# A change to a kernel

A Trainium2 kernel in raw Bass. Each change is traced through the code before it is run; then its result is given, and at the end why.

## The inputs

From the reference program:

~~~python
D_MODEL = 1024
BATCH = 1
SEQ = 256
DEPTH = 1
RET_HEADS = 8
RET_HEAD_DIM = 128
RET_WIDTH = RET_HEADS * RET_HEAD_DIM
RET_CHUNK = 128
ROPE_BASE = 10000.0
GN_EPS = 1e-5
POOL_WINDOWS = (2, 4, 8, 16)
POOL_GROUPS = len(POOL_WINDOWS)
POOL_WIDTH = D_MODEL
POOL_GROUP = POOL_WIDTH // POOL_GROUPS
N_BRANCHES = 2
IN_WIDTH = 4 * RET_WIDTH + POOL_WIDTH + N_BRANCHES * D_MODEL
N_EXPERTS = 32
TOP_K = 4
D_FF = D_MODEL
SWIGLU_ALPHA = 1.702
SWIGLU_LIMIT = 7.0
EXPERT_BLOCK = 128
PLE_DIM = 256
RMS_EPS = 1e-6
kernel_name = "hybrid_retention_pool_moe_block"
_drawn_inputs = setup_inputs
def setup_inputs(seed: int = 0) -> dict:
    key = jax.random.key(seed)
    ks = jax.random.split(key, 24)
    f32 = jnp.float32
    nrm = lambda k, shape, scale: jax.random.normal(k, shape, f32) * scale
    L = DEPTH
    return {
        "x": nrm(ks[0], (BATCH, SEQ, D_MODEL), 1.0),
        "p": nrm(ks[1], (DEPTH, BATCH, SEQ, PLE_DIM), 1.0),
        "positions": jnp.broadcast_to(jnp.arange(SEQ, dtype=jnp.int32)[None], (BATCH, SEQ)),
        "g_mix_norm": 1.0 + nrm(ks[2], (L, D_MODEL), 0.05),
        "w_in": nrm(ks[3], (L, D_MODEL, IN_WIDTH), D_MODEL ** -0.5),
        "g_ret_norm": 1.0 + nrm(ks[4], (L, RET_WIDTH), 0.05),
        "w_pool": nrm(ks[5], (L, POOL_GROUPS, POOL_GROUP, POOL_GROUP), POOL_GROUP ** -0.5),
        "pool_scale": 1.0 + nrm(ks[6], (L, POOL_WIDTH), 0.05),
        "w_branch": nrm(ks[7], (L, N_BRANCHES, RET_WIDTH, D_MODEL), RET_WIDTH ** -0.5),
        "w_out": nrm(ks[8], (L, D_MODEL, D_MODEL), D_MODEL ** -0.5),
        "g_ffn_norm": 1.0 + nrm(ks[9], (L, D_MODEL), 0.05),
        "w_router": nrm(ks[10], (L, D_MODEL, N_EXPERTS), D_MODEL ** -0.5),
        "b_router": nrm(ks[11], (L, N_EXPERTS), 0.01),
        "w_gate_up": nrm(ks[12], (L, N_EXPERTS, D_MODEL, 2 * D_FF), D_MODEL ** -0.5),
        "b_gate_up": nrm(ks[13], (L, N_EXPERTS, 2 * D_FF), 0.01),
        "w_down": nrm(ks[14], (L, N_EXPERTS, D_FF, D_MODEL), D_FF ** -0.5),
        "b_down": nrm(ks[15], (L, N_EXPERTS, D_MODEL), 0.01),
        "g_ple_norm": 1.0 + nrm(ks[16], (L, D_MODEL), 0.05),
        "w_ple_gate": nrm(ks[17], (L, D_MODEL, D_MODEL), D_MODEL ** -0.5),
        "w_ple_proj": nrm(ks[18], (L, PLE_DIM, D_MODEL), PLE_DIM ** -0.5),
        "g_final": 1.0 + nrm(ks[19], (D_MODEL,), 0.05),
    }
def setup_inputs(seed=0):
    import zlib
    import numpy as np
    out = dict(_drawn_inputs(seed))
    spreads = {}
    factors = {'b_gate_up': 8.0, 'b_down': 8.0, 'g_ple_norm': 7.371}
    for name, (base, spread) in spreads.items():
        noise = np.random.default_rng([zlib.crc32(name.encode()), seed]).standard_normal(out[name].shape)
        drawn = base * np.exp(spread * noise) if base else spread * noise
        out[name] = __import__('jax').numpy.asarray(drawn.astype(out[name].dtype))
    for name, factor in factors.items():
        out[name] = (out[name] * factor).astype(out[name].dtype)
    return out
~~~

## The kernel

This version passes the check below. Parts that the changes do not touch are left out, as marked.

~~~python
from contextlib import ExitStack
import concourse.bass as bass
from concourse import mybir
F32 = mybir.dt.float32
F32R = mybir.dt.float32r
I32 = mybir.dt.int32
ALU = mybir.AluOpType
ACT = mybir.ActivationFunctionType
AX = mybir.AxisListType
P = 128
SEQ, D = 256, 1024
TILES = SEQ // P
KD = D // P
HEADS = 8
N_EXPERTS, TOP_K = 32, 4
WINDOWS = (2, 4, 8, 16)
BLOCK = 64
# ... lines 18 to 25 left out
N = 512
COLUMN_BLOCKS = [0, 1, 2, 3, 4, 5, 8, 9, 6, 7, 10, 11, 12, 13]
POOL_AFTER = 12
MIXER_SLOTS = 6
POOL_CHUNK = 2 * POOL_AFTER
BRANCH, OUT = len(COLUMN_BLOCKS), len(COLUMN_BLOCKS) + 4
MIXER_BLOCKS = OUT + 2
MIXER_CHUNKS = 2 * MIXER_BLOCKS + 1
PARTS = 4
# ... lines 35 to 41 stand in the diff
RING = (0, 1, 2, 4, 5, 3)
BIGS = len(RING)
FINE_RING = (0, 1, 2, 3, 4, 5, 8, 9, 10, 11, 6, 7)
EXTRAS = 6
ALL_USED = FINE + (PAIRS - 1) * PER_PAIR
PLE_BLOCK = MIXER_BLOCKS
def chunk_of(piece):
    c = piece // 2
# ... lines 50 to 55 left out
ONES = TRI + P
IOTA = ONES + P
# ... lines 58 to 65 stand in the diff
    def __init__(self, sem, tag):
# ... lines 67 to 73 stand in the diff
        self.act_ready = sem(tag + "_act_ready")
        self.act_xposed = sem(tag + "_act_xposed")
        self.actT_ready = sem(tag + "_actT_ready")
        self.os_ready = sem(tag + "_os_ready")
        self.sw_ready = sem(tag + "_sw_ready")
        self.swt_done = sem(tag + "_swt_done")
        self.st_ready = sem(tag + "_st_ready")
# ... lines 81 to 84 left out
        self.order = sem(tag + "_order")
# ... lines 86 to 90 left out
        self.start, self.per_turn, self.before = self.n, per_turn, self.n
# ... lines 92 to 97 left out
def build(nc, t):
    ctx = ExitStack()
    with ctx:
        def sem(name):
            return ctx.enter_context(nc.semaphore(name))
        def sb(name, shape, over=None, before=0):
            views = []
            if over:
                with ExitStack() as freed:
                    if before:
                        freed.enter_context(nc.sbuf_tensor(name + "_before", [P, before], F32))
                    for n, part in over:
                        views.append(freed.enter_context(nc.sbuf_tensor(n, part, F32R)))
            return [ctx.enter_context(nc.sbuf_tensor(name, shape, F32))] + views
        ring, w_split = sb("ring", [P, SLOTS, SLOT], (("w_split", [P, PIECES, 2, PIECE]),), MIXER_SLOTS * SLOT)
        x, = sb("x", [P, TILES, D])
        transposed = [P, KD, SEQ]
        xn, over_xn = sb("xn", [P, TILES, D], (("over_xn", transposed),))
        hT, over_hT = sb("hT", transposed, (("over_hT", transposed),))
        B = [sb(f"B{i}", [P, 2048], ((f"over_B{i}", transposed),)) for i in range(9)]
        over_B2, over_B3, over_B4, over_B5 = (B[i][1] for i in (2, 3, 4, 5))
        B = [buffers[0] for buffers in B]
# ... lines 120 to 125 stand in the diff
        mergedT_parts = (over_B5, over_xn)
        ps = ctx.enter_context(nc.psum_tensor("ps", [P, 8, N], F32))
        ident = const[:, IDENT:IDENT + P]
        tri = const[:, TRI:TRI + P]
        ones = const[:, ONES:ONES + P]
        def rows(buf, width=D):
# ... lines 132 to 149 left out
        hg_rows = B[6][0:KD // 2, 3 * P:5 * P]
# ... lines 151 to 154 left out
        nsin = B[8][:, 4 * P:5 * P].rearrange("p (t f) -> p t f", t=TILES)
# ... lines 156 to 163 stand in the diff
        onehot, weighted = (B[3][:, i:i + SEQ].rearrange("p (t s) -> p t s", t=TILES) for i in (256, 512))
        p_in = B[3][:, 768:1280].rearrange("p (t n) -> p t n", t=TILES)
        pT = B[3][:, 1280:1792].rearrange("p (c s) -> p c s", c=2)
        EP = N_EXPERTS + 2
        at = [0]
        def piece(n):
            at[0] += n
            return B[4][:, at[0] - n:at[0]]
# ... lines 172 to 174 left out
        logit = piece(TILES * 36).rearrange("p (t e) -> p t e", t=TILES)
        marked = piece(TILES * 36).rearrange("p (t e) -> p t e", t=TILES)
        top = piece(TILES * 8).rearrange("p (t e) -> p t e", t=TILES)
        mask = piece(TILES * N_EXPERTS).rearrange("p (t e) -> p t e", t=TILES)
        mask_flat = mask.rearrange("p t e -> p (t e)")
        expo = piece(TILES * N_EXPERTS).rearrange("p (t e) -> p t e", t=TILES)
        counts = piece(N_EXPERTS)[0:1, :].bitcast(I32)
# ... lines 182 to 189 stand in the diff
        ple = rows(B[7])
        b_down = B[8][0:N_EXPERTS, 0:D]
        g_final = B[8][:, D:2 * D]
        result = rows(B[0])
        ple_gate = B[1][:, :].rearrange("p (h t n) -> p h t n", h=2, t=TILES)
        pos, ss, rstd, neg, tot = (small[:, 2 * i:2 * i + 2] for i in range(5))
        ss_half = small[:, 10:10 + 2 * TILES].rearrange("p (n t) -> p n t", n=2)
# ... lines 197 to 202 stand in the diff
        extra_loaded = [sem(f"extra_loaded{i}") for i in range(EXTRAS)]
# ... lines 204 to 206 left out
        hT_hi, ypT_hi, yrT_hi, mT_hi = map(sem, ("hT_hi", "ypT_hi", "yrT_hi", "mT_hi"))
        pool_projected = sem("pool_projected")
        pos_cast, vec_psum, vecs_read = map(sem, ("pos_cast", "vec_psum", "vecs_read"))
        angles_ready, sin_ready = sem("angles_ready"), sem("sin_ready")
        ss_ready, xn_ready, xT_psum, hT_ready = map(sem, ("ss_ready", "xn_ready", "xT_psum", "hT_ready"))
        hT_first, logitT_psum, logitT_ready = map(sem, ("hT_first", "logitT_psum", "logitT_ready"))
        gate_first_tile, half_squares, scaled = map(sem, ("gate_first_tile", "half_squares", "scaled"))
# ... lines 214 to 216 left out
        rotated, qkT_psum, qkT_ready, kz_ready = map(sem, ("rotated", "qkT_psum", "qkT_ready", "kz_ready"))
        ret_psum, scores_ready, kv_ready, ret_read = map(sem, ("ret_psum", "scores_ready", "kv_ready", "ret_read"))
        square_in, squared, sig_g = sem("square_in"), sem("squared"), sem("sig_g")
        pool_psum, mixT_ready, ypT_ready = map(sem, ("pool_psum", "mixT_ready", "ypT_ready"))
        yret_ready, yrT_psum, yrT_ready = map(sem, ("yret_ready", "yrT_psum", "yrT_ready"))
        branch_read, mT_psum, mT_ready, x_ready = map(sem, ("branch_read", "mT_psum", "mT_ready", "x_ready"))
        logits_psum, exp_in, exp_ready = map(sem, ("logits_psum", "exp_in", "exp_ready"))
        mask_ready, comb_ready, route_psum, route_ready = map(sem, ("mask_ready", "comb_ready", "route_psum", "route_ready"))
        bias_psum, bias_read, ple_read = map(sem, ("bias_psum", "bias_read", "ple_read"))
        pT_psum, pT_ready, ple_psum = sem("pT_psum"), sem("pT_ready"), sem("ple_psum")
        gate_sig, out_ready = sem("gate_sig"), sem("out_ready")
        first = ExpertSemaphores(sem, "first")
        more = ExpertSemaphores(sem, "more")
# ... lines 230 to 302 left out
        left_body = {n: sem(f"left_body_{n}") for n in ("sp", "pe", "act", "dve")}
        def more_pairs(name, eng, body, skipped, before=None):
# ... lines 305 to 321 left out
        def _(sp):
            def load(c, src, k):
                if c >= MIXER_SLOTS:
                    former = c - MIXER_SLOTS
                    if former == POOL_CHUNK:
                        sp.wait_ge(pool_projected, 4)
                    else:
                        sp.wait_ge(lo_ready, 2 * (former - (former > POOL_CHUNK)) + 2)
                dst = ring[:, c % MIXER_SLOTS, :].rearrange("p (k n) -> p k n", k=k)
                sp.dma_start(dst, src).then_inc(mixer_loaded[c % MIXER_SLOTS], 16)
            for i in range(TILES):
                sp.dma_start(x[:, i, :], t["x"][0, i * P:(i + 1) * P, :]).then_inc(x_loaded[i], 16)
            for i, g in enumerate((t["g_mix_norm"], t["g_ret_norm"], t["pool_scale"], t["g_ffn_norm"], t["g_ple_norm"])):
                sp.dma_start(vec_rows[KD * i:KD * (i + 1), :], g[0].rearrange("(k p) -> k p", p=P)).then_inc(vec_loaded, 16)
            sp.dma_start(hg_rows, t["g_ffn_norm"][0].rearrange("(m q) -> m q", q=2 * P)).then_inc(vec_loaded, 16)
            sp.dma_start(pos_int, t["positions"][0].rearrange("(i p) -> i p", p=P)).then_inc(vec_loaded, 16)
# ... lines 338 to 357 left out
            def load_fine(f):
# ... lines 359 to 366 left out
                sp.dma_start(fine_slot(f), w).then_inc(fine_signal(f), 16)
            def load_big(s, q, e):
# ... lines 369 to 374 left out
                sp.dma_start(big_slot(q), w).then_inc(s.loaded[RING[q % BIGS]], 16)
            def load_early(f):
                former = MIXER_CHUNKS - 1 - (MIXER_CHUNKS - 1 - f) % MIXER_SLOTS
                sp.wait_ge(lo_ready, 2 * (former - 1) + 2)
                load_fine(f)
            def load_after_piece(f):
                piece = PARTS * MIXER_BLOCKS - 1 - (PARTS * MIXER_BLOCKS - 1 - (fine_unit(f) - MIXER_SLOTS)) % PIECES
                sp.wait_ge(piece_used, piece + 1)
                load_fine(f)
            load_early(5)
            sp.wait_ge(piece_used, PARTS * (BRANCH + 3))
# ... lines 386 to 388 left out
            sp.wait_ge(branch_read, 3)
            load_fine(16)
# ... lines 391 to 398 stand in the diff
            load_early(4)
# ... lines 400 to 402 left out
            sp.wait_ge(logitT_psum, 1)
            load_fine(14)
            for q in range(3):
                sp.wait_ge(used, 2 * q + 2)
                load_big(first, q, 2 + q % 2)
            for f in range(SLOTS + EXTRAS, FINE):
                sp.wait_ge(used, f - SLOTS - EXTRAS + 7)
                load_fine(f)
            for q in range(3, BIGS):
                sp.wait_ge(used, SLOTS + EXTRAS + 2 * (q - 3) + 2)
                load_big(first, q, 2 + q % 2)
            for q in range(BIGS, PER_PAIR):
                sp.wait_ge(used, FINE + q - BIGS + 1)
                load_big(first, q, 2 + q % 2)
            with sp.Fori(2, PAIRS) as pair:
                for q in range(PER_PAIR):
                    sp.wait_ge(used, PER_PAIR * pair + q + FINE - PER_PAIR - BIGS + 1)
                    load_big(first, q, 2 * pair + q % 2)
            def body(j, e, low):
                for q in range(PER_PAIR):
                    if q >= BIGS:
                        sp.wait_ge(more.chunk_used, PER_PAIR * j + q - BIGS + 1)
                    load_big(more, q, e)
                sp.wait_ge(more.pair_done, j + 1)
            def skipped():
                for s in range(BIGS):
                    sp.sem_inc(more.loaded[s], 32)
            sp.wait_ge(route_ready, 1)
            more_pairs("sp", sp, body, skipped, before=(used, ALL_USED))
            w_gate = t["w_ple_gate"][0].rearrange("(k p) n -> p k n", p=P)
            for n in range(2):
                for half in range(2):
                    at = 2 * n + half
                    sp.wait_ge(used, ALL_USED - BIGS + at // 2 + 1)
                    sp.dma_start(ring[:, at, :].rearrange("p (k n) -> p k n", k=4),
                                 w_gate[:, 4 * half:4 * half + 4, n * N:(n + 1) * N]).then_inc(mixer_loaded[at], 16)
            for i in range(TILES):
                sp.wait_ge(scaled, i + 1)
                sp.wait_ge(out_ready, i + 1)
                sp.dma_start(t["y"][0, i * P:(i + 1) * P, :], result[:, i, :]).then_inc(stored, 16)
            sp.wait_ge(stored, 16 * TILES)
        @block.tensor
        def _(pe):
            def mm(out, lhsT, rhs, start, stop):
                return pe.matmul(out, lhsT, rhs, start=start, stop=stop, skip_group_check=True)
# ... lines 448 to 470 left out
            def project(block, parts, n_bank, ready=None):
                for part in range(PARTS):
                    if ready:
                        pe.wait_ge(*ready(part))
                    pe.wait_ge(lo_ready, PARTS * block + part + 1)
                    products(PARTS * block + part, part, 0, parts, n_bank)
                    products(PARTS * block + part, part, 1, parts, n_bank).then_inc(piece_used, 1)
            def project_by_tile(block, parts, n_bank, first_done):
                for part in range(PARTS):
                    pe.wait_ge(lo_ready, PARTS * block + part + 1)
                    last = products(PARTS * block + part, part, 0, parts, n_bank)
# ... lines 482 to 491 stand in the diff
            for j in range(2):
                transpose_bank(x, 4 + j, j, xT_psum)
            pe.wait_ge(vec_loaded, 16 * 7)
            pe.transpose(ps[:, 0, 0:5 * KD], vec_rows, ident[0:5 * KD, 0:5 * KD])
            for j in range(2):
                pe.transpose(ps[:, 0, 48 + 4 * j:52 + 4 * j], hg_rows[:, j::2], ident[0:KD // 2, 0:KD // 2])
# ... lines 498 to 592 left out
            for unit in range(4):
# ... lines 594 to 597 left out
                if unit == 0:
                    pe.wait_ge(ypT_ready, KD)
# ... lines 600 to 603 left out
            for turn in range(4):
                half, n = turn // 2, turn % 2
                for which in range(2):
                    part, piece = 2 * half + which, PARTS * OUT + 2 * turn + which
                    pe.wait_ge(mT_ready, part + 1)
                    pe.wait_ge(lo_ready, piece + 1)
                    products(piece, part, 0, mergedT_parts, 2 * n)
                    products(piece, part, 1, mergedT_parts, 2 * n).then_inc(piece_used, 1)
# ... lines 612 to 620 left out
            pe.wait_ge(router_loaded, 32)
            for c in range(KD):
                if c < 4:
                    pe.wait_ge(hT_first, c + 1)
                if c >= 4 and c % 2 == 0:
                    pe.wait_ge(hT_ready, KD + c // 2 - 1)
                last = mm(ps[0:N_EXPERTS, 0, 0:SEQ], w_router[:, c, :], hT[:, c, :], c == 0, c == KD - 1)
            last.then_inc(logitT_psum, 1)
            pe.wait_ge(logitT_ready, 1)
            for i in range(TILES):
# ... lines 631 to 641 stand in the diff
                    for i in range(TILES):
                        for b in range(2):
                            k = 4 * b + c
                            last = mm(ps[:, 6 + b, c * P:(c + 1) * P],
# ... lines 646 to 655 left out
            def gate_up(s, pair):
                per = blocks_of(s, pair, False)
                for c in range(KD):
                    if c % 4 == 0:
                        pe.wait_ge(s.hg_ready, 2 * pair + 1 + c // 4)
# ... lines 661 to 664 left out
            def act_to_width(s, pair):
                for half in range(2):
                    pe.wait_ge(s.act_ready, 2 * pair + half + 1)
# ... lines 668 to 670 left out
            def down(s, pair, bank=4):
                per = blocks_of(s, pair, True)
                for c in range(KD):
                    if c % 4 == 0:
                        pe.wait_ge(s.actT_ready, 2 * pair + 1 + c // 4)
# ... lines 676 to 685 left out
            def scatter(s, pair):
                pe.wait_ge(s.st_ready, pair + 1)
                pe.wait_ge(s.os_ready, pair + 1)
                for i in range(4):
                    n, tile = i // 2, i % 2
# ... lines 691 to 697 stand in the diff
                    for i in range(TILES):
                        last = pe.transpose(ps[:, 4, c * SEQ + i * P:c * SEQ + (i + 1) * P],
                                            p_in[:, i, c * P:(c + 1) * P], ident)
                last.then_inc(pT_psum, 1)
# ... lines 702 to 709 stand in the diff
                    last.then_inc(ple_psum, 1)
            def route_rest():
                pe.wait_ge(comb_ready, 1)
                pe.wait_ge(first.hg_ready, 2 * (REST_PAIR + 2))
                for i in range(TILES):
                    pe.transpose(ps[0:N_EXPERTS, 7, i * P:(i + 1) * P], comb[:, i, 0:N_EXPERTS], ident)
                for i in range(TILES):
                    last = mm(ps[0:1, 7, SEQ:SEQ + N_EXPERTS], ones[:, 0:1], mask[:, i, :], i == 0, i == TILES - 1)
# ... lines 718 to 729 stand in the diff
                gate_up(first, pair)
                if not is_first:
                    scatter(first, pair - 1)
                    scatter_weights(first, pair)
                    act_to_width(first, pair)
                    if not is_last:
                        pe.wait_ge(first.acc_done, 4 * pair - 2)
                        gather(first, pair + 1)
                else:
                    gather(first, 1)
                    scatter_weights(first, 0)
                    act_to_width(first, 0)
                if is_last:
                    pe.wait_ge(first.acc_done, 4 * pair - 2)
# ... lines 744 to 758 stand in the diff
                pair_steps(pair)
            pair_steps(PAIRS - 1, is_last=True)
            pe.wait_ge(first.acc_done, 4 * (PAIRS - 1))
            scatter(first, PAIRS - 1)
            def body(j, e, low):
                pe.wait_ge(first.acc_done, 4 * PAIRS)
                gather(more, j)
# ... lines 766 to 771 left out
                pe.wait_ge(more.pair_done, j + 1)
# ... lines 773 to 785 left out
            def step(ins):
                own[0] += 1
                ins.then_inc(mean_square, 1)
                pool.wait_ge(mean_square, own[0])
# ... lines 790 to 805 left out
        def _(act_eng):
            e = act_eng
            e.dma_start(const[:, 0:EARLY], t["const"][:, 0:EARLY]).then_inc(early_loaded, 16)
            split = [0]
            def split_hi(end):
                for p in range(split[0], end):
# ... lines 812 to 815 left out
                    nc.scalar.copy(w_split[:, p % PIECES, 0, :], piece_of(p)).then_inc(hi_ready, 1)
# ... lines 817 to 825 left out
            split_hi(1)
# ... lines 827 to 832 stand in the diff
                if i:
# ... lines 834 to 838 left out
            def copies_qk(n):
                for j in range(4):
                    e.wait_ge(qkT_psum, 4 * n + j + 1)
                    nc.scalar.copy((qT, kT)[n][:, 2 * j:2 * j + 2, :], bank_cols(4 + j, 2)).then_inc(qkT_ready, 1)
# ... lines 843 to 849 left out
            def read_kv(g):
                e.wait_ge(ret_psum, 5 * g + 3)
                nc.scalar.copy(kv, ps[:, 6, :]).then_inc(kv_ready, 1)
            for j in range(4):
# ... lines 854 to 859 stand in the diff
            e.wait_ge(rotated, 8)
# ... lines 861 to 863 left out
            def silu_block(j):
                n = j % 2
                split_hi(ahead(j))
                e.wait_ge(piece_used, PARTS * (j + 1))
# ... lines 868 to 873 stand in the diff
            silu_block(9)
# ... lines 875 to 877 left out
            read_block(10, gates[0], ACT.Sigmoid)
# ... lines 879 to 884 stand in the diff
            high(ypoolT_parts, pool_projected, 0, G_POOL, ypT_hi)
# ... lines 886 to 888 left out
            for j in range(4):
                split_hi(ahead(BRANCH + 2) if j < 2 else ahead(OUT))
# ... lines 891 to 902 stand in the diff
                nc.scalar.activation(hT[:, c, :], ps[:, 4 + c // 2, (c % 2) * SEQ:(c % 2 + 1) * SEQ], ACT.Copy,
# ... lines 904 to 915 left out
            def sigmoid(s, pair):
                e.wait_ge(s.gate_ready, pair + 1)
                nc.scalar.activation(sig, gate, ACT.Sigmoid, scale=ALPHA).then_inc(s.sig_ready, 1)
            def read_actT(s, pair):
                for half in range(2):
                    e.wait_ge(s.act_xposed, 2 * pair + half + 1)
                    nc.scalar.copy(B[2][:, half * N:(half + 1) * N], ps[:, half, :]).then_inc(s.actT_ready, 1)
            def read_down(s, pair, bank=4):
# ... lines 924 to 957 stand in the diff
            split_hi(PARTS * PLE_BLOCK + PARTS)
# ... lines 959 to 992 left out
        def _(dve):
            ve = nc.vector
            counts_of = {}
            order = [vec_order]
            def step(ins, s=None):
                s = s or order[0]
                c = counts_of.setdefault(id(s), Count())
                ins.then_inc(s, 1)
                c.n += 1
                dve.wait_ge(s, c.value())
# ... lines 1003 to 1011 left out
            def post(ins, s):
# ... lines 1013 to 1055 left out
            for j in range(4):
# ... lines 1057 to 1059 left out
                for i in range(TILES):
                    src = heads4(ps[:, 2 * n + i, :])
                    step(ve.tensor_tensor(rot_a.rearrange("p (h f) -> p h f", f=64),
                                          ps[:, 2 * n + i, :].rearrange("p (h f) -> p h f", f=64),
                                          per_head(cos[:, i, :], 8), ALU.mult))
                    step(ve.tensor_tensor(heads4(rot_b)[:, :, 0, :], src[:, :, 1, :], per_head(nsin[:, i, :], 4), ALU.mult))
                    step(ve.tensor_tensor(heads4(rot_b)[:, :, 1, :], src[:, :, 0, :], per_head(sin[:, i, :], 4), ALU.mult), read_dve)
                    step(ve.tensor_tensor(dst[:, i, n * N:(n + 1) * N], rot_a, rot_b, ALU.add), rotated)
# ... lines 1068 to 1073 stand in the diff
            def decay_scores(g):
                for c in range(TILES):
                    dve.wait_ge(ret_psum, 5 * g + c + 1)
                    step(ve.tensor_tensor(scoresT[:, c, 0:N], ps[:, 4 + c, :],
                                          const[:, DMAT + g * N:DMAT + (g + 1) * N], ALU.mult), scores_ready)
            def read_ret(g):
# ... lines 1080 to 1082 left out
                step(ve.tensor_tensor(cross.rearrange("p (h f) -> p h f", f=P), bank_cols(7, 4),
                                      across(const[:, XI + 4 * g:XI + 4 * g + 4], P), ALU.mult))
                step(ve.tensor_tensor(ret[:, 1, g * N:(g + 1) * N], cross, ps[:, 5, :], ALU.add), ret_read)
            def silu(j):
                n = j % 2
                for i in range(TILES):
# ... lines 1089 to 1094 stand in the diff
            read_ret(0)
# ... lines 1096 to 1117 left out
            for unit in range(4):
# ... lines 1119 to 1132 left out
                if unit >= 2:
                    for j in (2 * unit - 4, 2 * unit - 3):
                        dve.wait_ge(mT_hi, j + 1)
                        post(ve.tensor_tensor(mergedT_parts[1][:, 2 * j:2 * j + 2, :], bank_cols(4 + j, 2),
                                              mergedT_parts[0][:, 2 * j:2 * j + 2, :].bitcast(F32), ALU.subtract), mT_ready)
# ... lines 1138 to 1142 left out
            for j in range(2, 4):
# ... lines 1144 to 1149 stand in the diff
            dve.wait_ge(logitT_psum, 1)
            step(ve.tensor_copy(logitT, ps[0:N_EXPERTS, 0, 0:SEQ]), logitT_ready)
            dve.wait_ge(rstd_ready, 3)
            dve.wait_ge(logits_psum, 1)
            for i in range(TILES):
                step(ve.scalar_tensor_tensor(logit[:, i, 0:N_EXPERTS], ps[:, 6, i * N_EXPERTS:(i + 1) * N_EXPERTS],
                                             rstd[:, i:i + 1], b_router, ALU.mult, ALU.add))
# ... lines 1157 to 1173 left out
            def read_route():
                dve.wait_ge(route_psum, 2)
                step(ve.tensor_copy(combT, ps[0:N_EXPERTS, 7, 0:SEQ]))
                step(ve.tensor_copy(count_f, ps[0:1, 7, SEQ:SEQ + N_EXPERTS]))
                step(ve.tensor_copy(counts, count_f))
                step(ve.tensor_reduce(count_top_f, count_f, AX.X, ALU.max))
                step(ve.tensor_copy(count_top, count_top_f), route_ready)
# ... lines 1181 to 1205 left out
            def activate(s, pair):
                step(ve.scalar_tensor_tensor(up, up, 1.0, gate, ALU.add, ALU.mult))
                dve.wait_ge(s.sig_ready, pair + 1)
                for half in range(2):
                    columns = slice(half * N, (half + 1) * N)
                    step(ve.tensor_tensor(gate[:, columns], up[:, columns], sig[:, columns], ALU.mult), s.act_ready)
            def read_weights(s, pair):
                dve.wait_ge(s.swt_done, pair + 1)
                step(ve.tensor_copy(scatterT, ps[:, 2, 0:SEQ]), s.st_ready)
            def accumulate(s, pair):
                for i in range(4):
                    dve.wait_ge(s.scattered, 4 * pair + i + 1)
# ... lines 1218 to 1240 stand in the diff
                        z = x[:, tile, n * N:(n + 1) * N]
                        step(ve.tensor_tensor(z, z, ps[:, SUM_BANKS[i], :], ALU.add), bias_read)
            make_onehot(first, (0, 1))
            softmax()
            read_gather(first, 0)
# ... lines 1246 to 1252 stand in the diff
                    for s, n in turn.items():
                        own(s).enter(pair - begin, n)
# ... lines 1255 to 1261 stand in the diff
            accumulate(first, PAIRS - 1)
            more_turn = per_turn(more, more.order)
# ... lines 1264 to 1269 stand in the diff
                clamp(more, j)
                activate(more, j)
                read_weights(more, j)
                accumulate(more, j)
                dve.sem_inc(more.pair_done, 1)
                for s, n in more_turn.items():
                    assert own(s).n == n, (s, own(s).n, n)
            def skipped():
                for s, n in more_turn.items():
                    dve.sem_inc(s, n)
                dve.sem_inc(more.pair_done, 1)
# ... lines 1281 to 1305 left out
def constants():
# ... lines 1307 to 1313 left out
    c[:, IOTA:DMAT] = np.arange(1, DMAT - IOTA + 1)
    scale = float(P) ** -0.5
    log_gamma = np.log1p(-np.exp2(-5.0 - np.arange(HEADS)))
    for h in range(HEADS):
        d = r[None, :] - r[:, None]
        c[:, DMAT + h * P:DMAT + (h + 1) * P] = np.where(d >= 0, np.exp(log_gamma[h] * np.maximum(d, 0)) * scale, 0)
# ... lines 1320 to 1326 stand in the diff
        m = ((lag >= 0) & (lag < w)) / np.minimum(pos + 1, w)[None, :] - np.eye(SEQ)
        at = POOLM + 3 * P * i
        c[:, at:at + P], c[:, at + P:at + 2 * P], c[:, at + 2 * P:at + 3 * P] = m[:P, :P], m[:P, P:], m[P:, P:]
    return c
_INS = ["x", "p", "positions", "g_mix_norm", "w_in", "g_ret_norm", "w_pool", "pool_scale", "w_branch", "w_out",
        "g_ffn_norm", "w_router", "b_router", "w_gate_up", "b_gate_up", "w_down", "b_down", "g_ple_norm",
        "w_ple_gate", "w_ple_proj", "g_final"]
def kernel(**inputs):
# ... lines 1335 to 1341 stand in the diff
               for n, a in arrays.items()}
    tensors["y"] = nc.dram_tensor("out_y", (1, SEQ, D), F32, kind="ExternalOutput").ap()
    build(nc, tensors)
    return run_bass_kernel_spmd(nc, [arrays], core_ids=[0]).results[0]["out_y"]
~~~

## The check

Each version is built for the chip and then run in the instruction-level simulator with its race detector on. The run must end, and the outputs must be finite and agree with the reference within bounds. A version can fail by a data race, a semaphore race, a deadlock, NaN or inf, wrong values, a read of memory that it has not written, or a refusal by the build. The simulator fills memory that was never written with NaN and refuses most reads of bytes that still belong to an earlier tile.

## Change 1, to the kernel above

~~~diff
--- before.py
+++ after.py
@@ -35,7 +35,7 @@
 PIECE = 2 * N
 PIECES = 6
 PAIRS = N_EXPERTS // 2
-REST_PAIR = PAIRS // 2
+EMBED_PAIR, REST_PAIR = PAIRS // 4, PAIRS // 2
 BIG = 2 * SLOT
 FINE_UP, FINE = 2 * KD, 3 * KD
 BIG_UP, PER_PAIR = KD, KD + KD // 2
@@ -58,8 +58,8 @@
 DMAT = IOTA + BLOCKS_MAX * BLOCK + BLOCK
 ZETA = DMAT + HEADS * P
 XI = ZETA + HEADS
-SEL = XI + HEADS
-POOLM = SEL + P
+EYE = XI + HEADS
+POOLM = EYE + N_EXPERTS
 N_CONST = POOLM + 3 * len(WINDOWS) * P
 G_MIX, G_RET, G_POOL, G_FFN, G_PLE, G_HG = (KD * i for i in range(6))
 class ExpertSemaphores:
@@ -67,7 +67,7 @@
         self.onehot_ready = sem(tag + "_onehot_ready")
         self.gathered = sem(tag + "_gathered")
         self.hg_ready = sem(tag + "_hg_ready")
-        self.bias_loaded = sem(tag + "_bias_loaded")
+        self.sel_ready = sem(tag + "_sel_ready")
         self.gate_ready = sem(tag + "_gate_ready")
         self.up_read = sem(tag + "_up_read")
         self.sig_ready = sem(tag + "_sig_ready")
@@ -120,6 +120,9 @@
         const, = sb("const", [P, N_CONST])
         vecs, = sb("vecs", [P, 6 * KD])
         small, = sb("small", [P, 64])
+        router, = sb("router", [P, (KD + 1) * N_EXPERTS])
+        bias_split = ctx.enter_context(nc.sbuf_tensor("bias_split", [P, 2 * D], F32R))
+        sel = ctx.enter_context(nc.sbuf_tensor("sel", [P, P], F32R))
         hT_parts = (over_hT, over_xn)
         ypoolT_parts = (over_B4, over_B2)
         yretT_parts = (over_B3, over_hT)
@@ -156,8 +159,9 @@
         scratch = B[8][:, D:2 * D]
         hg = B[0][:, 0:D].rearrange("p (k s) -> p k s", k=KD)
         gate, up, sig = B[0][:, D:2 * D], B[1][:, 0:D], B[1][:, D:2 * D]
-        bias_rows = B[5][0:2, :]
-        bias_rows_first = B[0][0:2, :]
+        bias_raw = B[5][0:2 * N_EXPERTS, :]
+        bias_all = bias_split[0:2 * N_EXPERTS, :]
+        bias_lo = bias_split[N_EXPERTS:2 * N_EXPERTS, :]
         actT = B[2][:, 0:D].rearrange("p (k s) -> p k s", k=KD)
         slot_rows = B[2][:, D:2 * D]
         scatterT = B[3][:, 0:SEQ]
@@ -182,8 +186,8 @@
         count_f = piece(N_EXPERTS)[0:1, :]
         count_top = piece(1)[0:1, :].bitcast(I32)
         count_top_f = piece(1)[0:1, :]
-        w_router = piece(KD * N_EXPERTS).rearrange("p (k e) -> p k e", k=KD)
-        b_router = piece(N_EXPERTS)
+        w_router = router[:, 0:KD * N_EXPERTS].rearrange("p (k e) -> p k e", k=KD)
+        b_router = router[:, KD * N_EXPERTS:]
         logitT = piece(SEQ)[0:N_EXPERTS, :]
         assert at[0] <= 2048
         w_proj = B[6][:, :].rearrange("p (c n) -> p c n", c=2)
@@ -197,6 +201,7 @@
         mean, var, exponent = (small[:, i:i + 16] for i in (16, 32, 48))
         x_loaded = [sem(f"x_loaded{i}") for i in range(TILES)]
         vec_loaded, early_loaded, const_loaded = map(sem, ("vec_loaded", "early_loaded", "const_loaded"))
+        bias_loaded, bias_hi, bias_ready = map(sem, ("bias_loaded", "bias_hi", "bias_ready"))
         router_loaded, late_loaded = sem("router_loaded"), sem("late_loaded")
         p_loaded, proj_loaded, stored = map(sem, ("p_loaded", "proj_loaded", "stored"))
         vec_order = sem("vec_order")
@@ -391,8 +396,6 @@
             load_early(2)
             load_early(3)
             sp.wait_ge(branch_read, 4)
-            for row in range(2):
-                sp.dma_start(bias_rows_first[row:row + 1, :], t["b_gate_up"][0, row:row + 1, :]).then_inc(first.bias_loaded, 16)
             load_fine(17)
             sp.wait_ge(mT_psum, 4)
             load_fine(13)
@@ -482,10 +485,10 @@
                 last.then_inc(first_done, 1)
                 for part in range(PARTS):
                     products(PARTS * block + part, part, 1, parts, n_bank).then_inc(piece_used, 1)
-            def up_bias(s, pair, banks=range(4), rows=bias_rows):
-                pe.wait_ge(s.bias_loaded, 32 * pair + 32)
+            def up_bias(s, pair, banks=range(4)):
+                pe.wait_ge(s.sel_ready, pair + 1)
                 for n in banks:
-                    mm(ps[:, n, :], const[0:2, SEL:SEL + P], rows[:, n * N:(n + 1) * N], True, False)
+                    mm(ps[:, n, :], sel[0:2 * N_EXPERTS, :], bias_all[:, n * N:(n + 1) * N], True, False)
             pe.wait_ge(early_loaded, 16)
             for i in range(TILES):
                 pe.wait_ge(x_loaded[i], 16)
@@ -631,11 +634,11 @@
                 last = pe.transpose(ps[:, 6, i * N_EXPERTS:(i + 1) * N_EXPERTS], logitT[:, i * P:(i + 1) * P],
                                     ident[0:N_EXPERTS, 0:N_EXPERTS])
             last.then_inc(logits_psum, 1)
-            up_bias(first, 0, range(0, 3), bias_rows_first)
+            up_bias(first, 0, range(0, 3))
             pe.wait_ge(mask_ready, 1)
             mm(ps[:, 4, 0:2 * N_EXPERTS], tri, mask_flat, True, False)
             mm(ps[:, 4, N_EXPERTS:2 * N_EXPERTS], ones, mask[:, 0, :], False, True).then_inc(route_psum, 1)
-            up_bias(first, 0, range(3, 4), bias_rows_first)
+            up_bias(first, 0, range(3, 4))
             def gather(s, pair):
                 pe.wait_ge(s.onehot_ready, pair + 1)
                 for c in range(KD // 2):
@@ -691,7 +694,8 @@
                     mm(ps[:, SUM_BANKS[i], :], scatterT[:, tile * P:(tile + 1) * P],
                        slot_rows[:, n * N:(n + 1) * N], True, True).then_inc(s.scattered, 1)
             def project_ple():
-                pe.wait_ge(first.os_ready, REST_PAIR + 1)
+                pe.wait_ge(first.os_ready, EMBED_PAIR + 1)
+                pe.wait_ge(first.hg_ready, 2 * (EMBED_PAIR + 2))
                 pe.wait_ge(p_loaded, 16)
                 pe.wait_ge(proj_loaded, 16)
                 for c in range(2):
@@ -702,8 +706,6 @@
                 pe.wait_ge(pT_ready, 1)
                 for i in range(4):
                     n, tile = i // 2, i % 2
-                    if i == 1:
-                        pe.wait_ge(route_ready, 1)
                     for c in range(2):
                         last = mm(ps[:, SUM_BANKS[i], :], pT[:, c, tile * P:(tile + 1) * P],
                                   w_proj[:, c, n * N:(n + 1) * N], c == 0, c == 1)
@@ -718,12 +720,13 @@
                 last.then_inc(route_psum, 1)
             def output_bias():
                 pe.wait_ge(late_loaded, 32)
+                pe.wait_ge(first.os_ready, REST_PAIR + 1)
+                pe.wait_ge(route_ready, 1)
                 for i in range(4):
                     n, tile = i // 2, i % 2
-                    pe.wait_ge(ple_read, i + 1)
                     mm(ps[:, SUM_BANKS[i], :], combT[:, tile * P:(tile + 1) * P], b_down[:, n * N:(n + 1) * N],
                        True, True).then_inc(bias_psum, 1)
-            def pair_steps(pair, is_first=False, is_last=False, has_rest=False):
+            def pair_steps(pair, is_first=False, is_last=False, has_rest=False, has_embedding=False):
                 if not is_first:
                     pe.wait_ge(first.st_ready, pair)
                     up_bias(first, pair)
@@ -744,15 +747,20 @@
                 elif not is_first:
                     pe.wait_ge(first.acc_done, 4 * pair)
                 down(first, pair, 6 if is_last else 4)
+                if has_embedding:
+                    project_ple()
+                    pe.wait_ge(ple_read, 4)
                 if has_rest:
                     route_rest()
-                    project_ple()
                     output_bias()
                     pe.wait_ge(bias_read, 4)
             pe.wait_ge(xn_ready, TILES)
             gather(first, 0)
             pair_steps(0, is_first=True)
-            with pe.Fori(1, REST_PAIR) as pair:
+            with pe.Fori(1, EMBED_PAIR) as pair:
+                pair_steps(pair)
+            pair_steps(EMBED_PAIR, has_embedding=True)
+            with pe.Fori(EMBED_PAIR + 1, REST_PAIR) as pair:
                 pair_steps(pair)
             pair_steps(REST_PAIR, has_rest=True)
             with pe.Fori(REST_PAIR + 1, PAIRS - 1) as pair:
@@ -827,6 +835,8 @@
             high(hT_parts, xT_psum, 0, G_MIX, hT_hi, 4, range(4, KD))
             split_hi(4)
             e.dma_start(const[:, EARLY:], t["const"][:, EARLY:]).then_inc(const_loaded, 16)
+            for part in range(2):
+                e.dma_start(bias_raw[part * N_EXPERTS:(part + 1) * N_EXPERTS, :], t["b_gate_up"][0]).then_inc(bias_loaded, 16)
             split_hi(ahead(-1))
             for i in range(TILES):
                 e.wait_ge(x_loaded[i], 16)
@@ -854,6 +864,8 @@
                 split_hi(ahead(j))
             e.wait_ge(rstd_ready, 1)
             read_block(4, v, ACT.Copy)
+            e.wait_ge(bias_loaded, 32)
+            nc.scalar.copy(bias_all, bias_raw).then_inc(bias_hi, 1)
             copies_qk(0)
             read_block(5, v, ACT.Copy)
             copies_qk(1)
@@ -868,6 +880,7 @@
                 for i in range(TILES):
                     nc.scalar.activation(silu_g[:, i, n * N:(n + 1) * N], ps[:, 2 * n + i, :], ACT.Sigmoid,
                                          scale=rstd[:, i:i + 1]).then_inc(sig_g, 1)
+            e.wait_ge(bias_ready, 1)
             silu_block(8)
             e.wait_ge(ret_read, 1)
             read_kv(1)
@@ -879,6 +892,8 @@
             for j in range(4):
                 e.wait_ge(pool_psum, j + 1)
                 nc.scalar.copy(mixedT[:, 2 * j:2 * j + 2, :], bank_cols(4 + j, 2)).then_inc(mixT_ready, 1)
+            e.dma_start(w_router, t["w_router"][0].rearrange("(k p) n -> p k n", p=P)).then_inc(router_loaded, 16)
+            e.dma_start(b_router, t["b_router"].to_broadcast([P, N_EXPERTS])).then_inc(router_loaded, 16)
             e.dma_start(b_down, t["b_down"][0]).then_inc(late_loaded, 16)
             e.dma_start(g_final, t["g_final"].unsqueeze(0).to_broadcast([P, D])).then_inc(late_loaded, 16)
             read_block(11, gates[0], ACT.Sigmoid)
@@ -891,12 +906,7 @@
                 e.wait_ge(mT_psum, j + 1)
                 nc.scalar.copy(mergedT_parts[0][:, 2 * j:2 * j + 2, :], bank_cols(4 + j, 2)).then_inc(mT_hi, 1)
             e.wait_ge(branch_read, 4)
-            e.dma_start(w_router, t["w_router"][0].rearrange("(k p) n -> p k n", p=P)).then_inc(router_loaded, 16)
-            e.dma_start(b_router, t["b_router"].to_broadcast([P, N_EXPERTS])).then_inc(router_loaded, 16)
             e.dma_start(p_in, t["p"][0, 0].rearrange("(i p) n -> p i n", p=P)).then_inc(p_loaded, 16)
-            def load_bias(s, experts):
-                for h, ex in enumerate(experts):
-                    e.dma_start(bias_rows[h:h + 1, :], t["b_gate_up"][0, bass.ds(ex, 1), :]).then_inc(s.bias_loaded, 16)
             for c in range(4):
                 if c % 2 == 0:
                     e.wait_ge(xT_psum, 4 + c // 2 + 1)
@@ -924,34 +934,31 @@
                 e.wait_ge(s.chunk_used, used_after(s, pair, True))
                 nc.scalar.copy(slot_rows, two_banks(bank)).then_inc(s.os_ready, 1)
             sigmoid(first, 0)
-            load_bias(first, (2, 3))
             read_actT(first, 0)
             read_down(first, 0)
             def inner_pair(pair):
                 sigmoid(first, pair)
-                load_bias(first, (2 * pair + 2, 2 * pair + 3))
                 read_actT(first, pair)
                 read_down(first, pair)
             e.dma_start(w_proj, t["w_ple_proj"][0].rearrange("(c p) n -> p c n", p=P)).then_inc(proj_loaded, 16)
-            with e.Fori(1, REST_PAIR) as pair:
+            with e.Fori(1, EMBED_PAIR) as pair:
                 inner_pair(pair)
-            inner_pair(REST_PAIR)
+            inner_pair(EMBED_PAIR)
             e.wait_ge(pT_psum, 1)
             nc.scalar.copy(pT, bank_cols(4, 2)).then_inc(pT_ready, 1)
-            with e.Fori(REST_PAIR + 1, PAIRS - 1) as pair:
+            with e.Fori(EMBED_PAIR + 1, PAIRS - 1) as pair:
                 inner_pair(pair)
             sigmoid(first, PAIRS - 1)
             read_actT(first, PAIRS - 1)
             read_down(first, PAIRS - 1, 6)
             def body(j, ex, low):
                 e.wait_ge(first.scattered, 4 * PAIRS)
-                load_bias(more, (ex, ex))
                 sigmoid(more, j)
                 read_actT(more, j)
                 read_down(more, j)
                 e.wait_ge(more.pair_done, j + 1)
             def skipped():
-                for s, n in ((more.bias_loaded, 32), (more.sig_ready, 1), (more.actT_ready, 2), (more.os_ready, 1)):
+                for s, n in ((more.sig_ready, 1), (more.actT_ready, 2), (more.os_ready, 1)):
                     e.sem_inc(s, n)
             more_pairs("act", e, body, skipped)
             e.wait_ge(used, ALL_USED)
@@ -1068,6 +1075,8 @@
             dve.wait_ge(const_loaded, 16)
             split_lo(ahead(4))
             split_lo(ahead(5))
+            dve.wait_ge(bias_hi, 1)
+            step(ve.tensor_tensor(bias_lo, bias_raw[N_EXPERTS:, :], bias_lo.bitcast(F32), ALU.subtract), bias_ready)
             dve.wait_ge(qkT_psum, 8)
             k0 = k[:, 0, :].rearrange("p (h f) -> p h f", f=P)
             step(ve.tensor_tensor(k0, k0, across(const[:, ZETA:ZETA + HEADS], P), ALU.mult), kz_ready)
@@ -1089,6 +1098,11 @@
                     dve.wait_ge(sig_g, 2 * (j - 8) + i + 1)
                     z = silu_g[:, i, n * N:(n + 1) * N]
                     step(ve.scalar_tensor_tensor(z, ps[:, 2 * n + i, :], rstd[:, i:i + 1], z, ALU.mult, ALU.mult), read_dve)
+            def select_bias(s, experts):
+                for h, e in enumerate(experts):
+                    (step if h else post)(ve.tensor_scalar(sel[0:2 * N_EXPERTS, h * BLOCK:(h + 1) * BLOCK], ones[0:2 * N_EXPERTS, 0:BLOCK],
+                                                           const[0:2 * N_EXPERTS, bass.ds(e + EYE, 1)], None, ALU.mult),
+                                          s.sel_ready if h else order[0])
             split_lo(ahead(6))
             decay_scores(0)
             split_lo(ahead(7))
@@ -1144,6 +1158,7 @@
                 dve.wait_ge(xT_psum, 4 + j + 1)
                 post(ve.tensor_tensor(hT[:, 2 * j:2 * j + 2, :], bank_cols(4 + j, 2),
                                       across(vecs[:, G_FFN + 2 * j:G_FFN + 2 * j + 2], SEQ), ALU.mult), hT_ready)
+            select_bias(first, (0, 1))
             step(ve.memset(logit[:, :, N_EXPERTS:], BIG))
             step(ve.memset(comb[:, :, N_EXPERTS:], 0.0))
             step(ve.memset(rank[:, :, N_EXPERTS:], 0.0))
@@ -1218,23 +1233,26 @@
                     n, tile = i // 2, i % 2
                     z = x[:, tile, n * N:(n + 1) * N]
                     step(ve.tensor_tensor(z, z, ps[:, SUM_BANKS[i], :], ALU.add), s.acc_done)
-            def pair_steps(pair, is_first=False, is_last=False, has_rest=False):
+            def pair_steps(pair, is_first=False, is_last=False, has_rest=False, has_embedding=False):
                 if not is_last:
                     make_onehot(first, (2 * pair + 2, 2 * pair + 3))
                 make_weighted(first, (2 * pair, 2 * pair + 1))
                 clamp(first, pair)
+                if not is_last:
+                    select_bias(first, (2 * pair + 2, 2 * pair + 3))
                 activate(first, pair)
                 if not is_first:
                     accumulate(first, pair - 1)
                 read_weights(first, pair)
                 if not is_last:
                     read_gather(first, pair + 1)
-                if has_rest:
-                    read_route()
+                if has_embedding:
                     for i in range(4):
                         dve.wait_ge(ple_psum, i + 1)
                         n, tile = i // 2, i % 2
                         step(ve.tensor_copy(ple[:, tile, n * N:(n + 1) * N], ps[:, SUM_BANKS[i], :]), ple_read)
+                if has_rest:
+                    read_route()
                     for i in range(4):
                         dve.wait_ge(bias_psum, i + 1)
                         n, tile = i // 2, i % 2
@@ -1246,7 +1264,8 @@
             pair_steps(0, is_first=True)
             def per_turn(s, order_sem):
                 return {s.onehot_ready: 1, s.sw_ready: 1, s.gate_ready: 1, s.up_read: 1, s.acc_done: 4,
-                        s.act_ready: 2, s.hg_ready: 2, s.st_ready: 1, order_sem: 3 + 3 + 1}
+                        s.act_ready: 2, s.hg_ready: 2, s.st_ready: 1, s.sel_ready: 1,
+                        order_sem: 3 + 3 + 1 + 1}
             turn = per_turn(first, vec_order)
             def inner_pairs(begin, end):
                 with dve.Fori(begin, end) as pair:
@@ -1255,7 +1274,9 @@
                     pair_steps(pair)
                     for s in turn:
                         own(s).leave(end - begin)
-            inner_pairs(1, REST_PAIR)
+            inner_pairs(1, EMBED_PAIR)
+            pair_steps(EMBED_PAIR, has_embedding=True)
+            inner_pairs(EMBED_PAIR + 1, REST_PAIR)
             pair_steps(REST_PAIR, has_rest=True)
             inner_pairs(REST_PAIR + 1, PAIRS - 1)
             pair_steps(PAIRS - 1, is_last=True)
@@ -1264,6 +1285,7 @@
             def body(j, e, low):
                 for s, n in more_turn.items():
                     own(s).n, own(s).base = 0, j * n
+                select_bias(more, (e, e))
                 make_onehot(more, (e, e), (low, low + BLOCK))
                 make_weighted(more, (e, e), (low, low + BLOCK))
                 read_gather(more, j)
@@ -1320,7 +1342,7 @@
         c[:, ZETA + h] = np.exp(log_gamma[h] * (P - 1 - r)) * scale
         c[:, XI + h] = np.exp(log_gamma[h] * (r + 1))
     for h in range(2):
-        c[h, SEL + h * BLOCK:SEL + (h + 1) * BLOCK] = 1.0
+        c[h * N_EXPERTS:(h + 1) * N_EXPERTS, EYE:EYE + N_EXPERTS] = np.eye(N_EXPERTS)
     pos = np.arange(SEQ)
     for i, w in enumerate(WINDOWS):
         lag = pos[None, :] - pos[:, None]
@@ -1335,7 +1357,7 @@
     import numpy as np
     import concourse.bacc as bacc
     from concourse.bass_utils import run_bass_kernel_spmd
-    nc = bacc.Bacc("TRN2", target_bir_lowering=False, num_devices=1)
+    nc = bacc.Bacc("TRN2", target_bir_lowering=False, num_devices=1, dynamic_dma_scratch_size=1024)
     arrays = {f"in_{n}": np.ascontiguousarray(inputs[n]) for n in _INS}
     arrays["in_const"] = constants()
     tensors = {n[3:]: nc.dram_tensor(n, a.shape, mybir.dt.from_np(a.dtype), kind="ExternalInput").ap()
~~~

### Trace

1. Hunks in order.
 - Adds `EMBED_PAIR = 4` (`REST_PAIR` is 8).
 - Replaces the `SEL` columns of `const` (128) by `EYE` (32).
 - Replaces `bias_loaded` per expert set by `sel_ready`.
 - Adds tiles `router`, `bias_split`, `sel`.
 - Puts `bias_raw` in B5 partitions 0-63; `bias_all` and `bias_lo` view `bias_split`.
 - Moves `w_router`, `b_router` out of B4.
 - Adds `bias_loaded`, `bias_hi`, `bias_ready`.
 - SP loses the `bias_rows_first` loads.
 - `up_bias` (banks 0-3) uses `sel` and `bias_all`.
 - PE: `project_ple` goes to pair 4; `output_bias` gets its own waits.
 - ACT: early bias load, hi copy, a `bias_ready` wait, earlier router load, no `load_bias`, pT copy after pair 4.
 - DVE: `bias_lo`, `select_bias`, ple reads at pair 4, one more order count.
 - Host: `EYE` values, `dynamic_dma_scratch_size=1024`.

2. Space. Per partition: `router` 288 × 4 = 1152 B, `bias_split` 2048 × 4 = 8192 B, `sel` 512 B; `const` loses 96 × 4 = 384 B. Growth is 9472 B. The Trainium skill gives a 16 KiB descriptor scratch; if the new argument sets its size in bytes, it frees 16384 − 1024 = 15360 B, more than the growth. The scratch serves SWDGE DMAs only; every printed DMA is issued by `sp` or `e` (ACT). The total cannot be formed from the printed lines, but it falls.

3. Values of the bias. `bias_raw` holds the 32 × 2048 biases twice, in partitions 0-31 and 32-63. ACT copies all 64 rows into F32R, then DVE overwrites rows 32-63 with raw minus hi. `EYE` holds the identity in both halves, so `const[0:64, EYE+e]` is 1 at rows e and 32+e. `select_bias` multiplies that column into 64 columns of ones per expert. The product gives hi[e] + lo[e] for slots 0-63 and the same with the second expert for 64-127. This equals the former two-row selection up to the split's rounding.

4. Operands. `sel[0:64]` and `bias_all` are both F32R with K = 64, M = 128, N = 512, one bank each. DVE reads `bias_raw[32:]` and `bias_lo`, both starting at partition 32, so quadrants agree. In `select_bias` all operands start at partition 0. The scalar `const[0:64, ds(e + EYE, 1)]` is [64, 1] F32; e is at most 31, inside the 32 columns. All legal.

5. First readers. Does anything read `bias_raw` before it arrives? ACT does `e.wait_ge(bias_loaded, 32)` after two DMAs of 16 on that semaphore, the full sum. DVE waits `bias_hi` 1 before rewriting rows 32-63, so the overwrite follows the ACT copy. `EYE` lies in the late part of `const`; DVE did `dve.wait_ge(const_loaded, 16)` just above `bias_hi`. PE waits only `sel_ready`, but that increment comes after DVE's `step` on `bias_ready`, itself after `bias_hi`. The chain covers both halves.

6. B5 reuse. ACT gets `e.wait_ge(bias_ready, 1)` before `silu_block(8)`, and `mergedT_parts[0]` is written later still. Earlier owners of B5, if any, are in left-out lines, so nothing printed shows a conflict.

7. Could the new waits close a cycle? ACT's bias copy waits only for a DMA and stands before `copies_qk(0)`. DVE waits `bias_hi` before `qkT_psum` 8, which already needs later PE work. DVE's `bias_ready` needs that copy and the `split_lo` steps before it, and ACT asks for it much later. No cycle.

8. `sel` rewriting. In pair p DVE selects for p+1 after `clamp(first, p)`, which consumes the gate and up banks, after the matmuls PE issued behind `up_bias(p)`. Matmuls complete in program order by the Trainium skill, so PE has read `sel`. Values: prologue gives 1, pair 0 gives 2, pair 7 gives 9, pair 14 gives 16; PE needs p+1, at pair 15 that is 16. The last pair selects nothing. For `more`, turn j waits j+1; DVE adds one in the body or, through `more_turn`, when skipped. The prior turn's `accumulate(more, j)` waits for scatters issued after its `up_bias`, so that write is ordered too.

9. The first half of `sel` is posted on `order[0]`, and only the second half raises `sel_ready`. Can PE see the second without the first? The Trainium skill calls the VectorE queue strict FIFO and says that the next op does not start until the pipe empties unless it is not held. Both instructions use the same start partitions, so a held start is not guaranteed, but the halves are of equal length on one in-order pipe, and the later finishes behind the earlier. How the detector treats this rests on left-out `post` conventions; some doubt stays.

10. Counts. Each turn adds one posted order increment and one `sel_ready`; `per_turn` says 3 + 3 + 1 + 1 and `s.sel_ready: 1`. That agrees with the assertion. `inner_pairs(1, 4)`, pair 4, `inner_pairs(5, 8)`, pair 8 and `inner_pairs(9, 15)` cover every pair once, as on PE and ACT (ACT: 1-3, 4, 5-14).

11. `project_ple` at pair 4. It waits `os_ready` 5, so ACT has read down banks 4 and 5, and `hg_ready` 12, which is 2 × 6 after `read_gather(5)`, so banks 6 and 7 are free. DVE runs `read_gather(5)` before the `ple_psum` waits, ACT runs `read_down(4)` before `pT_psum`. pT is copied out of bank 4 before `pT_ready`. PE then waits `ple_read` 4, so pair 5 cannot overwrite unread sums. The dropped `route_ready` wait guarded bank 7 against `read_route`, which is no longer nearby.

12. `output_bias` at pair 8. It follows `route_rest`, which waits `hg_ready` 20. `os_ready` 9 frees the down banks, `route_ready` 1 covers combT and the bank-7 read. PE waits `bias_read` 4 afterwards. DVE does `read_route` before `bias_psum`, so nothing circles.

13. Router. The new tile has no former owner, so the earlier DMA overwrites nothing; PE keeps `router_loaded` 32. With the SP bias loads gone, `up_bias(first, 0)` follows `logitT_ready` and `logits_psum` work, and `sel_ready` 1 stands before DVE's `logitT` copy, so bank 0 is guarded as needed.

14. Weighing. No certain fault was found. The riskiest new access is the `sel` rewrite against PE's previous `up_bias`, closed by `clamp(first, pair)` standing before `select_bias`. Remaining risk lies in unseen owners of B5 and in the posted half of `sel`. The forecast is a pass.

Verdict before the run: it passes the check (chance of passing: 80 in 100).

### Result

The version passed the check. It also gave the right result on a Trainium2 chip.

## Why change 1 passed

A near version failed with a data race:

~~~text
RaceCondition: Single-core race (core 0)
READ(B4) without proper synchronization with prior op WRITE(B4) which is DVE instruction #431, but this READ is only synchronized with DVE instructions through #430.
Prior Instruction I-5241 : DVE TensorCopy wait:S[route_psum]>=2 out=[dt.float32@B4_set:[[2048, 32], [1, 256]]] in=[dt.float32@ps_set+3584:[[4096, 32], [1, 256]]]  update:S[vec_order]++1
[cut]
~~~

From that version to this one:

~~~diff
--- before.py
+++ after.py
@@ -722,8 +722,7 @@
                 pe.wait_ge(late_loaded, 32)
                 pe.wait_ge(first.os_ready, REST_PAIR + 1)
+                pe.wait_ge(route_ready, 1)
                 for i in range(4):
                     n, tile = i // 2, i % 2
-                    if i == 1:
-                        pe.wait_ge(route_ready, 1)
                     mm(ps[:, SUM_BANKS[i], :], combT[:, tile * P:(tile + 1) * P], b_down[:, n * N:(n + 1) * N],
                        True, True).then_inc(bias_psum, 1)
~~~

`output_bias` is the riskiest place. Its matmuls take `combT` as an operand, and DVE writes that only in `read_route`: `step(ve.tensor_copy(combT, ps[0:N_EXPERTS, 7, 0:SEQ]))`. The last of the five steps there raises `route_ready`, and each `step` waits for its own increment, so `pe.wait_ge(route_ready, 1)` before the loop covers all of `combT` for all four matmuls.

The other waits in `output_bias` do not cover it: `late_loaded` is a DMA and `os_ready` is raised by ACT's `read_down`, and neither comes after the `combT` copy.

The near version waited only under `if i == 1:`, so the matmul of i = 0 was issued first. Its message fits: the prior write is a DVE TensorCopy that waits `route_psum` >= 2, reads `ps` at offset 3584 = 7 × 512, that is bank 7, over 32 partitions and 256 columns, and writes B4. That is the `combT` copy. The reader's instruction is cut; likely it is PE's first matmul, ordered only through DVE #430.

In the earlier kernel the same conditional wait stood in `project_ple`, which ran whole before `output_bias`. Moving `project_ple` to `EMBED_PAIR` took that cover away. The rule, from the code and the message: a matmul needs a wait that reaches its operand's writer. This version passed in the simulator and gave the right result on the chip; the near version on the chip is not run.

The trace in hindsight. Step 12 decided it: "`route_ready` 1 covers combT and the bank-7 read" is exactly the line the near version lacks for the first matmul. Step 14 nevertheless called the `sel` rewrite the riskiest access.

Step 10 says that its list covers every pair; the list covers pairs 1 to 14, and pairs 0 and 15 have calls of their own. Step 13 names `logitT_ready` but adds a false reason: "`sel_ready` 1 stands before DVE's `logitT` copy, so bank 0 is guarded". An increment before that copy guards nothing; `pe.wait_ge(logitT_ready, 1)`, raised by the copy itself, does.

Step 2 guessed the meaning of `dynamic_dma_scratch_size`; the build accepted the space. Step 6 rested on left-out owners of B5, step 9 on the left-out `post`; the pass shows that the detector accepted both. Step 11 took bank 7 from `SUM_BANKS`, whose value is not printed.

To carry over. When a block is moved away from the code that followed it, list the waits it performed for that code too, and check that each one now stands before the first loop trip that reads the guarded buffer.
